# A change to a kernel

A Trainium2 kernel in raw Bass. Each change is traced through the code before it is run; then its result is given, and at the end why.

## The inputs

From the reference program:

~~~python
D_MODEL = 1024
BATCH = 1
SEQ = 256
DEPTH = 2
GRID_W = 64
CTX_LEN = 256
N_EVEN = (DEPTH + 1) // 2
N_ODD = DEPTH // 2
EPS = 1e-6
GLA_HEADS = 4
GLA_DK = D_MODEL // 16
GLA_DV = D_MODEL // 8
GLA_RANK = 16
GLA_TAU = 16.0
GLA_CHUNK = 64
ML_HEADS = 4
ML_D = D_MODEL // 8
ML_CONV = 3
ML_CHUNK = 64
D_INNER = 2 * D_MODEL
SSD_HEADDIM = 64
SSD_HEADS = D_INNER // SSD_HEADDIM
SSD_GROUPS = 4
SSD_HPG = SSD_HEADS // SSD_GROUPS
SSD_STATE = 128
SSD_CONV = 3
SSD_CHUNK = 128
D_FF = 2816
FFN_CONV = 3
GLA_QK = GLA_HEADS * GLA_DK
GLA_V = GLA_HEADS * GLA_DV
ML_W = ML_HEADS * ML_D
EVEN_SIZES = (GLA_QK, GLA_QK, GLA_V, GLA_V, ML_W, ML_W, ML_W, ML_W, 4 * ML_HEADS)
EVEN_IN = sum(EVEN_SIZES)
SSD_BC = SSD_GROUPS * SSD_STATE
SSD_CONV_CH = D_INNER + 2 * SSD_BC
ODD_SIZES = (D_INNER, SSD_CONV_CH, 2 * SSD_HEADS)
ODD_IN = sum(ODD_SIZES)
DEPTH_2 = 1
HEAD_DIM = 64
BRANCH_WIDTH = D_MODEL // 2
N_BRANCHES = 4
Q_BLOCK = 128
FOX_HEADS = BRANCH_WIDTH // HEAD_DIM
LRU_BLOCKS = 8
def setup_inputs(seed=0):
    out = dict(first_inputs(seed))
    for name, value in second_inputs(seed + 1).items():
        if name != "x":
            out[name + "_2"] = value
    return out
def setup_inputs(seed=0):
    import zlib
    import numpy as np
    out = dict(_drawn_inputs(seed))
    spreads = {}
    factors = {'norm_ffn_g': 2.996,
     'ffn_conv_b': 6.872,
     'gla_ab': 7.436,
     'ml_conv_b': 8.0,
     'gla_norm_g': 7.282,
     'ml_norm_g': 3.371,
     'ssd_conv_b': 6.172,
     'ssd_d': 6.419,
     'ssd_norm_g': 3.463,
     'b_forget_2': 21.368,
     'qn_a_2': 8.0,
     'kn_a_2': 8.0,
     'conv_b_2': 5.325,
     'b_rg_a_2': 180.331,
     'b_rg_x_2': 62.397,
     'qn_c_2': 8.0,
     'kn_c_2': 8.0,
     'cmp_pos_2': 29.034,
     'ln_v_g_2': 7.893,
     'b_spatial_2': 2.904}
    for name, (base, spread) in spreads.items():
        noise = np.random.default_rng([zlib.crc32(name.encode()), seed]).standard_normal(out[name].shape)
        drawn = base * np.exp(spread * noise) if base else spread * noise
        out[name] = jnp.asarray(drawn.astype(out[name].dtype))
    for name, factor in factors.items():
        out[name] = (out[name] * factor).astype(out[name].dtype)
    return out
~~~

## The kernel

This version passes the check below. Parts that the changes do not touch are left out, as marked.

~~~python
from contextlib import ExitStack, contextmanager
import numpy as np
import concourse.bass as bass
from concourse import mybir
F32 = mybir.dt.float32
F32R = mybir.dt.float32r
BF16 = mybir.dt.bfloat16
I32 = mybir.dt.int32
ALU = mybir.AluOpType
ACT = mybir.ActivationFunctionType
AX = mybir.AxisListType
P = 128
D = 1024
KD = D // P
CTX, LAT = 256, 256
T = CTX + LAT
TT = T // P
LT = LAT // P
# ... lines 19 to 28 left out
SH, SP, SN, SG = 32, 64, 128, 4
SI = SH * SP
KI = SI // P
HD = 64
NH = 8
BW = 512
KB = BW // P
CB, CS = 32, 16
NC = (LAT - CB) // CS + 1
BANKS = 8
TPB = 8
# ... lines 40 to 42 left out
LAST_TICK = 1 << 20
LOG_EXP = "natural_log_exp_and_others"
# ... lines 45 to 51 stand in the diff
for _name, _count in SEGMENTS:
    FIRST_TILE[_name], N_TILES[_name] = _n, _count
# ... lines 54 to 56 left out
def blocks_of(name):
    first = FIRST_TILE[name] // TPB
    return list(range(first, first + N_TILES[name] // TPB))
# ... lines 60 to 73 left out
MOD_EVEN = 44
# ... lines 75 to 86 left out
COLUMNS = [
# ... lines 88 to 100 left out
class Count:
    def __init__(self, sem):
        self.sem, self.base, self.total = sem, 0, 0
    def up(self, n=1):
        self.total += n
        return self.sem, n
    def at(self, n):
        return self.sem, self.base + n
    def now(self):
        return self.sem, self.total
class Kit:
    def __init__(self, nc, ctx, dram):
# ... lines 113 to 115 left out
        def sb(name, shape, dtype=F32):
            return ctx.enter_context(nc.sbuf_tensor(name, shape, dtype))
# ... lines 118 to 124 left out
        self.ident = sb("identity", [P, P])
        self.ones = sb("ones", [P, P])
        self.tri_f = sb("tri_f", [P, P])
        self.tri_b = sb("tri_b", [P, P])
        self.small = sb("small", [P, 8])
        self.bank = ctx.enter_context(nc.psum_tensor("banks", [P, BANKS, 512], F32))
# ... lines 131 to 147 left out
        self.free = list(self.pool)
        self.issued = 0
    def col(self, name, i=0, n=1, rows=slice(0, P)):
        return self.cols[rows, COL[name] + i:COL[name] + i + n]
    def counts(self, n):
        return [self.free.pop() for _ in range(n)]
# ... lines 154 to 156 left out
        self.free = list(self.pool)
# ... lines 158 to 191 left out
    def __init__(self, eng, step):
        self.eng, self.step = eng, step
# ... lines 194 to 197 left out
    link(act.activation(out, total, ACT.Ln, bias=eps, scale=scale))
    return act.activation(out, out, ACT.Exp, scale=-0.5)
# ... lines 200 to 204 left out
    def __init__(self, out, tile, a, start, stop, ends, n=1, moving=False):
        self.out, self.tile, self.a, self.start, self.stop, self.ends = out, tile, a, start, stop, ends
        self.n, self.moving = n, moving
class Item:
    def __init__(self, products, empty, on="act", conv=None):
        self.products, self.empty, self.on, self.conv, self.of_posts = products, empty, on, conv, False
class Conv:
    def __init__(self, n, centre, bias, taps, finish, post=None):
        self.n, self.centre, self.bias, self.taps, self.finish, self.post = n, centre, bias, taps, finish, post
def tile_products(tile, nk, a, n):
    return [Product(lambda o: o[:, 0:n], tile + k, a(k), k == 0, k == nk - 1, (tile + k) % TPB == TPB - 1)
            for k in range(nk)]
def token_products(K, tile, width_h, tokens, width, cols=None):
    n = -(-width // P)
    groups = [[] for _ in tokens]
    for k in range(KD):
        t = tile + k * n
        for i, tok in enumerate(tokens):
            ends = i == len(tokens) - 1 and (t + n) % TPB == 0
# ... lines 224 to 235 stand in the diff
    items = [it for r in rounds for it in r]
    free = {"act": free_act, "dve": free_dve}
# ... lines 238 to 243 left out
    beside.free = free
# ... lines 245 to 252 left out
    first = items[0].products[0].tile // TPB
# ... lines 254 to 283 left out
        K.release[PLACE[PRODUCT_BLOCKS[g]]] = K.low_done.now()
# ... lines 285 to 287 left out
    K.last_place = last_place
    if mods:
        mods[0].plan(mods[1])
# ... lines 291 to 297 stand in the diff
                        q = e + j - banks
                        pe.wait_ge(*free[items[q].on].at(rank[q]))
                for k in range(len(r[0].products)):
                    for j, it in enumerate(r):
                        p = it.products[k]
# ... lines 303 to 308 stand in the diff
                        if b > seen:
                            seen = b
                            if plain:
                                wait_loaded(K, pe, PLACE[first + b])
                            else:
                                pe.wait_ge(*K.parts_ready[PART[first + b]])
# ... lines 315 to 344 left out
        def high_part(act, g):
# ... lines 346 to 349 left out
            act.activation(w_hi[:, g % PARTS, :], K.ring[:, place % RING, :], ACT.Copy).then_inc(*K.high_done.up())
# ... lines 351 to 515 left out
class Beside:
    def __init__(self):
        self.open = {}
    def borrow(self, rows, finished):
        pass
    def sync(self, sync):
        pass
    def gpsimd(self, pool):
        pass
    def tensor(self, pe, item):
        pass
    def scalar(self, act, item, emptied):
        pass
    def vector(self, dve, item, emptied):
        pass
    def steps(self, name, eng):
        return iter(())
    def half(self, name, eng, tick):
        if name not in self.open:
            steps = self.steps(name, eng)
            self.open[name] = [next(steps, None), steps]
        state = self.open[name]
        while state[0] is not None and state[0] <= tick:
            state[0] = next(state[1], None)
class Modulator:
    def __init__(self, K, cond):
        self.K, self.cond = K, cond
        self.unread = K.take(D, dtype=BF16)
        self.turned = K.take(KD, 2)
        self.planned = K.mod_done.total
# ... lines 546 to 561 left out
        K, j = self.K, b - FIRST_TILE["mod0"] // TPB
# ... lines 563 to 569 left out
        K = self.K
        dve.wait_ge(*K.silued.now())
        layer, j = divmod(b - FIRST_TILE["mod0"] // TPB, 48)
# ... lines 573 to 579 left out
        K = self.K
# ... lines 581 to 585 left out
        K = self.K
        dve.wait_ge(*K.mod_done.now())
        first = FIRST_TILE["mod0"] // TPB
        for layer in range(2):
# ... lines 590 to 619 left out
def residual_items(K, segment, nk, a, t0, gate):
    items = []
    for n in range(KD):
        def empty(dve, link, bank, n=n):
            for a, b, which in REGIONS:
                if a < t0:
                    continue
                xs, ps = K.x[:, n, a:b], bank[:, a - t0:b - t0]
                if gate is None:
                    ins = dve.tensor_tensor(xs, ps, xs, ALU.add)
                else:
                    ins = dve.scalar_tensor_tensor(xs, ps, gate(n, which), xs, ALU.mult, ALU.add)
            return ins
        items.append([Item(tile_products(FIRST_TILE[segment] + n * nk, nk, a, T - t0), empty, "dve")])
    return items
class Normalise:
    def __init__(self, K, t0, gain, shift_scale=None, rows=None, rstd=None, plain=None):
        self.rows, self.known, self.plain = rows, rstd, plain
        self.K, self.t0, self.gain, self.shift_scale, self.n = K, t0, gain, shift_scale, KD
    def take(self, rows):
        K, self.width = self.K, T - self.t0
# ... lines 641 to 644 left out
        self.rooted, self.scaled, self.normed, self.whole, self.high, self.ready, self.scalar_step = K.counts(7)
# ... lines 646 to 652 left out
        K = self.K
# ... lines 654 to 658 left out
        K, t0 = self.K, self.t0
# ... lines 660 to 666 left out
        layer, shift, _scale = self.shift_scale
# ... lines 668 to 686 left out
        K = self.K
# ... lines 688 to 694 left out
        K = self.K
# ... lines 696 to 718 left out
    def __init__(self, K, t0, beside=True, first=0):
        Beside.__init__(self)
        self.first = first
        self.K, self.t0, self.beside = K, t0, beside
        self.squared, self.added, self.summed = K.counts(3)
        if not first:
            self.place([K.take(T - t0) for _ in range(3 if beside else 2)])
# ... lines 726 to 748 left out
        self.before = emptied
# ... lines 750 to 768 left out
    def __init__(self, K, pairs, make=None):
        self.K, self.pairs, self.make, self.n = K, pairs, make, len(pairs)
# ... lines 771 to 792 left out
    rooted, scalar_step, normed = K.counts(3)
    with K.scope():
        rstd = K.take(T - t0)
# ... lines 796 to 816 left out
    filled, loads, tokens, ones, rooted = K.counts(5)
    sums = SumSquares(K, 0, False)
    on_tensor, blocks = blocks_of("mod0")[:MOD_PE], blocks_of("mod0")[MOD_PE:MOD_FIRST]
# ... lines 820 to 871 left out
    def __init__(self, hi, lo):
        self.hi, self.lo = hi, lo
# ... lines 874 to 879 left out
def feed_forward(K, layer, t0, mods=None):
    n = T - t0
    with K.scope():
        gated_hi, gated_lo = K.take(KF, n, dtype=F32R), K.take(KF, n, dtype=F32R)
        first = FIRST_TILE[f"up{layer}"]
        plain = first // TPB in PLAIN
        with K.scope() if plain else K.activations(KD * n):
            rounds = []
# ... lines 888 to 898 left out
            down = residual_items(K, f"down{layer}", KF, lambda k: (gated_hi[:, k, :], gated_lo[:, k, :]), t0,
                                  lambda m, which: K.mod[:, layer, 40 + m, which:which + 1])
            for r in down:
# ... lines 902 to 908 stand in the diff
    with K.activations(KD * T):
        parts = Split(K, [(f[name][:, j, :], *K.h_parts(T, base + j))
# ... lines 911 to 917 stand in the diff
    f["mq"], f["mk"] = K.take(4, T), K.take(4, T)
    f["gv"], f["mv"], f["mo"] = K.take(TT, GW), K.take(TT, MH, MD + 1), K.take(TT, GW)
    f["low"], f["li"], f["lf"] = K.take(T), K.take(T), K.take(T)
    return f
def even_projection(K, f, modulator, a2, gate_buffers):
    rounds, tile = [], FIRST_TILE["even_in"]
    gla = GlaSteps(K, f, a2, gate_buffers)
    def h(k):
        return K.h_parts(T, k)
    def one(empty, conv=None):
# ... lines 928 to 930 left out
    def put(dest, func, scale=1.0, after=None):
        def empty(act, bank):
            if after is not None:
                act.wait_ge(*after())
            return act.activation(dest, bank[0:dest.shape[0], :], func, scale=scale)
# ... lines 936 to 942 left out
        rounds.append([Item(g, empty(i)) for i, g in enumerate(groups)])
        tile += 4 * KD
    one(biased(f["low"], 49, "low_one"))
    for name, scale in (("gq", GK ** -0.5), ("gk", 1.0)):
# ... lines 947 to 958 left out
    def value(i):
        def empty(act, bank):
            act.wait_ge(*gla.all_scored())
            return act.activation(f["mv"][:, i, :, 0:MD], bank.rearrange("p (h v) -> p h v", v=MD), ACT.Copy)
        return empty
    tokens(value)
    for j in range(4):
        one(put(f["gg"][:, j, :], ACT.Copy, after=gla.keys_ended))
# ... lines 967 to 973 stand in the diff
    DECAYS, DIAGONAL, LEVELS, SPACING = 6, 11, 13, 4
    SUMS, KEYS, STATES, OUTPUTS, END = 41, (44, 46), (48, 50, 52), (54, 56), 61
    N_INTERVALS = 2 * GLEVELS
    def __init__(self, K, f, a2, gate_buffers):
        Beside.__init__(self)
        self.K, self.f, self.a2 = K, f, a2
# ... lines 980 to 999 left out
        self.pool_step, self.scalar_step, self.vector_step = K.counts(3)
# ... lines 1001 to 1055 left out
        K, f, B = self.K, self.f, self.BANK
# ... lines 1057 to 1158 left out
        K, f, B = self.K, self.f, self.BANK
# ... lines 1160 to 1166 left out
        link(act.activation(e, e, ACT.Exp, scale=-1.0))
        act.activation(e, e, ACT.Ln, bias=K.small[:, 1:2], scale=1.0).then_inc(*self.logged.up())
# ... lines 1169 to 1204 left out
        K, f, B = self.K, self.f, self.BANK
# ... lines 1206 to 1312 left out
    def __init__(self, K, f, parts, gcol, ecol):
        self.K, self.parts, self.gcol, self.ecol = K, parts, gcol, ecol
        R = self.R
        self.li, self.lf = f["li"][0:R, :], f["lf"][0:R, :]
        (self.step_a, self.step_v, self.logged, self.cleared, self.ems, self.floored, self.turned,
         self.kept) = K.counts(8)
# ... lines 1319 to 1327 left out
        link(act.activation(e, e, ACT.Exp, scale=-1.0))
        act.activation(e, e, ACT.Ln, bias=self.K.small[0:self.R, 1:2], scale=1.0).then_inc(*self.logged.up())
# ... lines 1330 to 1351 left out
        act.activation(self.em, self.em, ACT.Exp, scale=-1.0).then_inc(*self.floored.up())
    def turn(self, pe, g_bank, e_bank):
        pe.wait_ge(*self.floored.at(1))
        R = self.R
        for c in range(TT):
            pe.transpose(g_bank[:, c * R:c * R + R], self.li[:, c * P:c * P + P], self.K.ident[0:R, 0:R])
            mm = pe.transpose(e_bank[:, c * R:c * R + R], self.em[:, c * P:c * P + P], self.K.ident[0:R, 0:R])
        mm.then_inc(*self.turned.up())
# ... lines 1360 to 1363 left out
def mlstm(K, f, parts, gcol, ecol):
# ... lines 1365 to 1371 left out
    raised, scored, kept, eased, exped, weighted, made, unit_done, picks, vector_step = K.counts(10)
# ... lines 1373 to 1499 left out
    gatedh, squared, rooted, scaled, turned, vector_step = K.counts(6)
    squares = W[:, 0:2, :, :].rearrange("p u s t -> p (u s t)").rearrange("p (i v) -> p i v", v=MD)
    ss, rt = K.take(TT, MH), K.take(TT, MH)
    with nc.Block() as block:
        @block.vector
        def _(dve):
            link = Link(dve, vector_step)
            dve.tensor_tensor(hacc, hacc, f["mo"], ALU.mult).then_inc(*gatedh.up())
            dve.wait_ge(*rooted.at(1))
            link(dve.reciprocal(rt, rt))
            for c in range(TT):
                v = hacc[:, c, :].rearrange("p (h v) -> p h v", v=MD)
                dve.tensor_tensor(v, v, last(rt[:, c, :], MD), ALU.mult).then_inc(*scaled.up())
# ... lines 1513 to 1518 left out
        def _(act):
# ... lines 1520 to 1526 left out
            act.activation(rt, ss, ACT.Sqrt, bias=K.small[:, 0:1], scale=1.0 / MD).then_inc(*rooted.up())
        @block.tensor
        def _(pe):
            for c in range(TT):
                pe.wait_ge(*scaled.at(c + 1))
# ... lines 1532 to 1552 left out
def odd_mixer(K, mods):
    with K.scope():
        zs, xl, xc = K.take(KI, LAT), K.take(KI, LAT), K.take(KI, CTX)
        bt, ct, dcol = K.take(SG, T), K.take(SG, LAT), K.take(4, 64)
        rows = K.take(LAT, dtype=F32R), K.take(LAT, dtype=F32R)
# ... lines 1558 to 1560 left out
        with K.scope():
            normed = ssd_latent(K, xl, zs, bt, ct, dcol, rows, state)
        with K.activations(KI * LAT):
# ... lines 1564 to 1570 stand in the diff
    rounds = [[Item(tile_products(tile, KD, lambda k: K.h_parts(T, k), T),
                    lambda act, bank: act.activation(steps.dt, bank[0:64, :], ACT.Identity,
                                                     bias=K.col("ssd_dt_b", rows=slice(0, 64)), scale=1.0))]]
# ... lines 1574 to 1583 left out
        rounds.append([Item(tile_products(tile, KD, lambda k, n=n: K.h_parts(T, k, T - n, T), n), None, "act", conv)])
        tile += KD
    for c in range(KI):
        rounds.append([Item(tile_products(tile, KD, lambda k: K.h_parts(T, k, CTX, T), LAT),
# ... lines 1588 to 1594 stand in the diff
    BANK = 4
    DT, CHAIN, DECAYS, READY, TURN, COLUMNS, KEYS, GROUPS, SPACING = 6, 8, 27, 30, 34, 36, 48, 50, 4
    def __init__(self, K, xc, bt, dcol, rows, state):
        Beside.__init__(self)
        self.K, self.xc, self.bt, self.dcol, self.rows, self.state = K, xc, bt, dcol, rows, state
        self.R = R = slice(0, 64)
        self.dt, self.cum, self.e, self.t, self.w, self.w2 = (K.take(T)[R, :] for _ in range(6))
        self.wend, self.source, self.enter = (K.take(LAT)[R, :] for _ in range(3))
        self.acol = K.take(2)[R, :]
        self.keys, self.wx = K.take(LT, SG, SN), K.take(2, LT, 512)
        (self.exped, self.summed, self.decayed, self.ready, self.turned, self.placed, self.keys_turned, self.keys_kept,
         self.x_turned, self.weighted, self.states, self.kept, self.scalar_step, self.vector_step) = K.counts(14)
# ... lines 1607 to 1616 left out
        K, B = self.K, self.BANK
# ... lines 1618 to 1652 left out
        K, e = self.K, self.e
# ... lines 1654 to 1659 left out
        act.activation(e, e, ACT.Exp, scale=-1.0).then_inc(*self.exped.up())
# ... lines 1661 to 1663 left out
        act.activation(self.wend, self.wend, ACT.Exp, scale=-1.0)
# ... lines 1665 to 1681 left out
        K = self.K
# ... lines 1683 to 1731 left out
    ident, ahead = K.take(P, dtype=BF16), K.take(2, 2, P, dtype=BF16)
    rstd = zs[:, 0:SG, :]
    (spreads, enters, exped, weighted, scaled, used, picks, scored, masked, turned, kept, added, squared, summed, logged,
     vector_step) = K.counts(16)
# ... lines 1736 to 1749 left out
            def turn(g, s):
                if s:
                    pe.wait_ge(*kept.at(2 * g + 1))
                else:
                    pe.wait_ge(*masked.at(g + 1))
                for i in range(4):
                    mm = pe.transpose(K.bank[:, SIDE, i * P:i * P + P], xl[:, 4 * g + i, s * P:s * P + P], K.ident[:])
                mm.then_inc(*turned.up())
# ... lines 1758 to 1942 left out
    def __init__(self, K):
        self.K = K
        self.rg, self.spatial, self.spatial_b, self.ln = K.take(2, KB, P), K.take(8, P), K.take(P), K.take(BW)
    def load(self, sync):
        K = self.K
# ... lines 1948 to 1951 left out
def project2(K, f):
    first = FIRST_TILE["in2"]
    rounds, tile, item_of, item = [], first, {}, 0
# ... lines 1955 to 1957 left out
    def token_round(name, width, func):
        nonlocal tile, item
        groups = token_products(K, tile, LAT, range(LT), width)
        rounds.append([Item(g, lambda act, bank, i=i: act.activation(f[name][:, i, :], bank[:, 0:width], func))
                       for i, g in enumerate(groups)])
        tile += -(-width // P) * KD
        item_of[name] = item
# ... lines 1965 to 1977 stand in the diff
        item_of[name] = item
# ... lines 1979 to 1983 left out
            tile += KD
# ... lines 1985 to 1991 stand in the diff
    def take(self, *shape):
        n = int(np.prod(shape))
        piece, self.rest = self.rest[:, 0:n], self.rest[:, n:]
        if len(shape) == 1:
            return piece
# ... lines 1997 to 2006 stand in the diff
    def sync(self, sync):
        self.sparse.sync(sync)
# ... lines 2009 to 2018 left out
    def vector(self, dve, item, emptied):
        self.sparse.vector(dve, item, emptied)
        self.side.vector(dve, item - self.SIDE_BEGIN, emptied)
        for name, branch in (("ga", self.attention.forgetting), ("gb", self.side.xc), ("gc", self.attention.selected),
                             ("gd", self.f["ud"])):
            j = item - self.item_of[name]
            if 0 <= j < KB:
                dve.wait_ge(*emptied)
                if name == "ga":
                    dve.wait_ge(*self.attention.stored.at(j + 1))
                if name == "gc":
                    dve.wait_ge(*self.attention.stored.at(KB + j + 1))
                if name == "gd":
                    dve.wait_ge(*self.side.taken.at(j + 1))
# ... lines 2033 to 2043 stand in the diff
        self.pairs = [(0, j) for j in range(KB)] + [(branch, j) for j in range(KB) for branch in (1, 2)]
        self.prob, self.turned_p = K.take(2, 3 * P), K.take(2, 3 * P)
        self.forgetting, self.selected = K.take(KB, LAT), K.take(KB, LAT)
        self.top, self.sums = K.take(2, LT, 2), K.take(2, LT, 2)
        self.ident, self.ahead = K.take(P, dtype=BF16), K.take(2, P, dtype=BF16)
        self.flat = self.ahead.rearrange("p b t -> p (b t)")
        (self.masks, self.scored, self.negated, self.exped, self.normed, self.turned, self.kept, self.used, self.stored,
         self.vector_step) = K.counts(10)
# ... lines 2052 to 2064 left out
        at = P * (branch - 1) + j // 2 * HD
        return self.f["vs"][:, s, at:at + HD]
    def tensor_steps(self, pe):
        K, f, n = self.K, self.f, len(self.pairs)
        def score(p):
# ... lines 2070 to 2072 left out
            else:
                pe.wait_ge(*self.sparse.scaled.at(4))
                pe.wait_ge(*self.sparse.summed_up.at(1))
                pe.wait_ge(*self.sparse.kept.at(1))
# ... lines 2077 to 2091 left out
        def turn(p, e):
            if e == 0:
                pe.wait_ge(*self.normed.at(p + 1))
            if 2 * p + e:
                pe.wait_ge(*self.kept.at(2 * p + e))
            for i in range(3):
                mm = pe.transpose(K.bank[:, self.TURN, i * P:i * P + P], self.prob[:, e, i * P:i * P + P], K.ident[:])
            mm.then_inc(*self.turned.up())
        def weigh(p):
# ... lines 2101 to 2104 left out
            if p == 0:
                pe.wait_ge(*self.free["act"].at(self.item_of["vd"]))
            if begins and p:
                pe.wait_ge(*self.stored.at(p if not branch else KB + j))
# ... lines 2109 to 2113 left out
            if branch == 2:
                for t in range(LT):
                    mm = pe.matmul(K.bank[:, self.OUT, t * P:t * P + P],
                                   self.sparse.vblk[:, j // 2, j % 2 * 2:j % 2 * 2 + 2, :].rearrange("p j v -> p (j v)"),
                                   self.sparse.turned_p[:, t, j // 2, :], start=False, stop=t == LT - 1)
            mm.then_inc(*self.used.up())
# ... lines 2120 to 2134 stand in the diff
        def keep(p, e):
            act.wait_ge(*self.turned.at(2 * p + e + 1))
            if p:
                act.wait_ge(*self.used.at(p))
            act.activation(self.turned_p[:, e, :], K.bank[:, self.TURN, 0:3 * P], ACT.Copy).then_inc(*self.kept.up())
# ... lines 2140 to 2146 stand in the diff
                act.wait_ge(*self.negated.at(p + 1))
                if p:
                    act.wait_ge(*self.turned.at(2 * p))
                for e in range(2):
                    for t, cols in enumerate((slice(0, P), slice(P, 3 * P))):
                        ins = act.activation(self.prob[:, e, cols], K.bank[:, self.SCORE + e, cols], ACT.Exp,
                                             bias=self.top[:, p % 2, t, e:e + 1], scale=HD ** -0.5,
# ... lines 2154 to 2157 left out
    def vector_steps(self, dve):
        K, f, n = self.K, self.f, len(self.pairs)
# ... lines 2160 to 2172 left out
        for p in range(n + 1):
            at = self.BEGIN + self.SPACING * p
            if p < n:
# ... lines 2176 to 2186 left out
                if branch:
                    link(dve.tensor_tensor(sums, sums, f["gate"][:, :, NH * branch + 2 * j:NH * branch + 2 * j + 2], ALU.mult))
                for e in range(2):
                    for t, cols in enumerate((slice(0, P), slice(P, 3 * P))):
# ... lines 2191 to 2197 stand in the diff
    SLOT = 32
    SETS = (("qc", "qn_c"), ("kd", "kn_c"), ("qa", "qn_a"), ("ka", "kn_a"))
    SQUARE, SUM, ROOT, SCALE, SPACING = 5, 7, 9, 11, 4
# ... lines 2201 to 2210 stand in the diff
        self.w1, self.w2 = scratch.take(2, CB // 2, P), scratch.take(2, P)
        self.tb, self.swapped = scratch.take(2, CB // 2, 2, NC), scratch.take(2, LAT)
        self.hid_t, self.hid, self.sums = K.take(2, P), K.take(4, NC), K.take(LT, NH)
        self.kn, self.krt, self.ksq = K.take(2, NC), K.take(2, NC), K.take(2, NC)
        self.vblk = K.take(2, 4, HD)
        self.mask, self.neg = K.take(LT, NC), K.take(LT, NC)
        self.prob, self.peak = K.take(LT, NH, S), K.take(LT, NH)
        self.live = self.prob[:, :, :, 0:NC]
        self.turned_p = K.take(LT, 2, P)
        self.e, self.one = f["mg"][0:8, 28, :], f["mg"][0:8, 29, :]
        (self.heads, self.masked, self.squared, self.summed, self.rooted, self.scaled, self.swaps, self.posed,
# ... lines 2222 to 2228 stand in the diff
        sync.dma_start(self.w2, K.dram["cmp_w2"]).then_inc(*K.cmp_loaded.up(16))
# ... lines 2230 to 2245 left out
    def tensor(self, pe, item):
        K, f, S, u = self.K, self.f, self.SLOT, item
        i = self.set_at(u, self.SUM)
        if i is not None:
# ... lines 2250 to 2252 left out
            if i:
                pe.wait_ge(*self.rooted.at(i))
# ... lines 2255 to 2266 left out
        if u == self.TURN_HIDDEN:
# ... lines 2268 to 2271 left out
            mm.then_inc(*self.hid_turned.up())
        if u == self.KEYS:
            pe.wait_ge(*self.hid_kept.at(1))
# ... lines 2275 to 2282 left out
        if u == self.KEY_SUM:
            pe.wait_ge(*self.key_squared.at(1))
# ... lines 2285 to 2293 stand in the diff
                    mm = pe.matmul(K.bank[:, 4 + 2 * t + h % 2, (h // 2) * S:(h // 2) * S + NC],
# ... lines 2295 to 2303 left out
    def scalar(self, act, item, emptied):
        K, f, u = self.K, self.f, item
        i = self.set_at(u, self.ROOT)
        if i is not None:
            act.wait_ge(*self.summed.at(i + 1))
            if i:
                act.wait_ge(*self.scaled.at(i))
# ... lines 2311 to 2314 left out
        if u == self.SWAP:
            act.wait_ge(*emptied)
# ... lines 2317 to 2320 left out
        if u == self.FORGET:
            act.wait_ge(*emptied)
            link, e = Link(act, self.scalar_step), self.e
            act.preload_act_table_set(LOG_EXP)
# ... lines 2325 to 2330 stand in the diff
                act.activation(self.hid_t[0:2 * NC, i, :], K.bank[0:2 * NC, 6 + i, 0:P], ACT.Silu).then_inc(
                    *self.silued.up())
        if u == self.KEEP_HIDDEN:
            act.wait_ge(*self.hid_turned.at(1))
            act.activation(self.hid.rearrange("p g c -> p (g c)"), K.bank[:, 6, 0:4 * NC], ACT.Copy).then_inc(
# ... lines 2336 to 2356 left out
        K, f = self.K, self.f
# ... lines 2358 to 2366 left out
    def vector(self, dve, item, emptied):
        K, f, S, u = self.K, self.f, self.SLOT, item
# ... lines 2369 to 2371 left out
        if i is not None:
            dve.wait_ge(*emptied)
# ... lines 2374 to 2378 left out
        if i is not None:
            name, gain = self.SETS[i]
            dve.wait_ge(*self.rooted.at(i + 1))
            dve.scalar_tensor_tensor(f[name], f[name], K.col(gain), self.rt, ALU.mult, ALU.mult).then_inc(*self.scaled.up())
        if u == self.OWN:
            dve.wait_ge(*emptied)
# ... lines 2385 to 2409 left out
        if u == self.SHIFT:
            dve.wait_ge(*self.scored.at(1))
            dve.wait_ge(*self.placed.at(1))
            for t in range(LT):
# ... lines 2414 to 2417 left out
                link(dve.tensor_reduce(peak[:, t, :], live[:, t, :, :], AX.X, ALU.max))
# ... lines 2419 to 2425 stand in the diff
                link(dve.reciprocal(sums[:, t, :], sums[:, t, :]))
                link(dve.tensor_tensor(sums[:, t, :], sums[:, t, :], f["gate"][:, t, 0:NH], ALU.mult))
# ... lines 2428 to 2430 left out
class SideBranches:
    W, BANK = 4, 3
    CONV, GATES, SPACING = 1, 4, 4
    SOFTPLUS, CENTRE, SQUARE, MASK, NORM = 5, 6, 8, 10, 11
    DECAYS, EXPS, SQUARES, ROOT, INPUT, SCAN = 18, 19, 20, 21, 23, 24
    MIX, TAKE, MIX_SPACING = 20, 21, 3
    def __init__(self, K, f, side, scratch):
        self.K, self.f, self.side = K, f, side
        self.r, self.ig, self.m, self.a = scratch
        self.xc, self.halves = K.take(KB, LAT), K.take(2, KB)
        self.squares = self.a.rearrange("p a t -> p (a t)").rearrange("p (t w) -> p t w", t=LT)
        self.sp, self.mean, self.var = K.take(5, KB), K.take(LT), K.take(LT)
        (self.centred, self.conved, self.gated, self.sigmoided, self.absed, self.decays, self.exped, self.tanhed,
         self.scaled, self.rooted) = K.counts(10)
        self.middled, self.squared, self.deviated, self.normed, self.mixed, self.taken, self.scanned, self.halved = K.counts(8)
        self.vector_step, self.scalar_step = K.counts(2)
    def tensor(self, pe, u):
        K, f = self.K, self.f
# ... lines 2449 to 2459 left out
        if 0 <= j < KB and not rest:
            if j:
                pe.wait_ge(*self.taken.at(j))
            else:
                pe.wait_ge(*self.sigmoided.at(KB))
# ... lines 2465 to 2475 left out
    def scalar(self, act, u, emptied):
        K, f = self.K, self.f
# ... lines 2478 to 2480 left out
        if u == 0:
            act.wait_ge(*emptied)
# ... lines 2483 to 2508 left out
    def vector(self, dve, u, emptied):
        K, f = self.K, self.f
# ... lines 2511 to 2541 left out
        if u == self.SQUARES:
            dve.wait_ge(*self.tanhed.at(1))
            link(dve.tensor_tensor(xc, a, a, ALU.mult))
            dve.scalar_tensor_tensor(m, xc, 1.0, m, ALU.add, ALU.mult).then_inc(*self.scaled.up())
        if u == self.INPUT:
            dve.wait_ge(*self.rooted.at(1))
# ... lines 2548 to 2575 left out
def merge(K, f, out):
    nc = K.nc
    branches = ("ga", "gb", "gc", "gd")
    with K.activations(4 * KB * LAT):
        parts = Split(K, [(f[name][:, j, :], *K.h_parts(LAT, 4 * b + j))
                          for b, name in enumerate(branches) for j in range(KB)])
        tmp, total = K.take(LAT), K.take(LAT)
        merged_hi, merged_lo = K.take(KD, LAT, dtype=F32R), K.take(KD, LAT, dtype=F32R)
        first = FIRST_TILE["branch2"]
        rounds = []
        for n in range(KD):
            for b in range(4):
                def empty(dve, link, bank, n=n, b=b):
                    tanh = f["mg"][:, b * KD + n, :]
                    if b == 0:
                        return dve.scalar_tensor_tensor(total, tanh, 1.0, bank[:, 0:LAT], ALU.add, ALU.mult)
                    link(dve.scalar_tensor_tensor(tmp, tanh, 1.0, bank[:, 0:LAT], ALU.add, ALU.mult))
                    ins = dve.tensor_tensor(total, total, tmp, ALU.add)
                    if b == 3:
                        link(ins)
                        link(dve.tensor_scalar(merged_hi[:, n, :], total, 0.5, None, ALU.mult))
                        ins = dve.scalar_tensor_tensor(merged_lo[:, n, :], total, 0.5, merged_hi[:, n, :].bitcast(F32),
                                                       ALU.mult, ALU.subtract)
                    return ins
# ... lines 2600 to 2606 stand in the diff
        def _(sync):
            sync.dma_start(out, K.x[:, :, CTX:T]).then_inc(*stored.up(16))
            sync.wait_ge(*stored.at(16))
    K.stage_end()
def build(nc, dram, out):
    with ExitStack() as ctx:
        K = Kit(nc, ctx, dram)
        modulator = Modulator(K, K.take(2, D))
# ... lines 2615 to 2631 left out
def feature_tiles(w):
    k, n = w.shape
    return w.reshape(k // P, P, n // P, P).transpose(2, 0, 1, 3).reshape(-1, P, P)
def token_tiles(w):
    k, n = w.shape
    return w.reshape(k // P, P, n // P, P).transpose(0, 2, 1, 3).reshape(-1, P, P)
def widened(w):
    return np.concatenate([w, np.zeros((w.shape[0], P - w.shape[1]), w.dtype)], axis=1)
def rows_to_partitions(w):
    return w.reshape(-1, P, w.shape[1]).transpose(1, 0, 2)
def lay_out(v):
    f32 = np.float32
    parts = {}
# ... lines 2645 to 2650 left out
        up = v["ffn_w_up"][l]
# ... lines 2652 to 2655 left out
    gq, gk, gv, gg, mq, mk, mv, mo, mg = np.split(w, np.cumsum([256, 256, 512, 512, 512, 512, 512, 512]), axis=1)
# ... lines 2657 to 2671 left out
    names = ["qa", "ka", "va", "fa", "ga", "xb", "gb", "qc", "kc", "vc", "ks", "vs", "kw", "vw", "gate", "gc", "ud", "vd",
             "gd", "mg"]
    sizes = [BW, BW, BW, NH, BW, BW, BW, BW] + [128] * 6 + [24] + [BW] * 4 + [4096]
# ... lines 2675 to 2683 stand in the diff
    parts["branch2"] = [wb.reshape(-1, P, P)]
    parts["out2"] = [feature_tiles(v["w_out_2"][0])]
# ... lines 2686 to 2692 left out
        return np.concatenate([feature_columns(t) for t in w], axis=1)
# ... lines 2694 to 2728 left out
    for gate, name in enumerate(("w_rg_a_2", "w_rg_x_2")):
# ... lines 2730 to 2745 left out
def kernel(**inputs):
# ... lines 2747 to 2750 left out
    dram = {name: nc.dram_tensor("in_" + name, a.shape, F32, kind="ExternalInput").ap() for name, a in laid.items()}
# ... lines 2752 to 2756 left out
~~~

## The check

Each version is built for the chip and then run in the instruction-level simulator with its race detector on. The run must end, and the outputs must be finite and agree with the reference within bounds. A version can fail by a data race, a semaphore race, a deadlock, NaN or inf, wrong values, a read of memory that it has not written, or a refusal by the build. The simulator fills memory that was never written with NaN and refuses most reads of bytes that still belong to an earlier tile.

## Change 1, to the kernel above

~~~diff
--- before.py
+++ after.py
@@ -45,7 +45,7 @@
 SEGMENTS = [
     ("mod0", 48 * KD), ("mod1", 48 * KD), ("even_in", 31 * KD), ("even_out", 8 * 8), ("up0", 2 * KF * KD),
     ("down0", 8 * KF), ("ssd_in", 41 * KD), ("ssd_out", 8 * KI), ("up1", 2 * KF * KD), ("down1", 8 * KF),
-    ("in2", 86 * KD), ("branch2", 8 * 4 * KB), ("out2", 8 * KD),
+    ("in2", 85 * KD), ("branch2", 8 * 4 * KB), ("out2", 8 * KD),
 ]
 FIRST_TILE, N_TILES = {}, {}
 _n = 0
@@ -224,12 +224,12 @@
             groups[i].append(Product(lambda o: o[:, 0:width], t, K.h_parts(width_h, k, tok * P, tok * P + P),
                                      k == 0, k == KD - 1, ends, width / P, True))
     return groups
-def run_products(K, rounds, mods=None, prepare=None, beside=None, banks=BANKS, acc_slots=8):
+def run_products(K, rounds, mods=None, prepare=None, beside=None, banks=BANKS, acc_slots=8, fill=(0, 0)):
     with K.scope():
-        _run_products(K, rounds, mods, prepare, beside or Beside(), banks, acc_slots)
+        _run_products(K, rounds, mods, prepare, beside or Beside(), banks, acc_slots, fill)
 def first_together(rounds, n=TOGETHER):
     return [[it for r in rounds[:n] for it in r]] + rounds[n:]
-def _run_products(K, rounds, mods, prepare, beside, banks, acc_slots):
+def _run_products(K, rounds, mods, prepare, beside, banks, acc_slots, fill):
     nc = K.nc
     free_act, free_dve, tapped, finished, multiplied, cast, posted, vector_step = K.counts(8)
     w_hi, w_lo = K.w_hi, K.w_lo
@@ -291,7 +291,11 @@
     with nc.Block() as block:
         @block.tensor
         def _(pe):
+            def idle(n, bank):
+                for _ in range(n):
+                    pe.matmul(K.bank[:, bank, 0:P], K.ident[:], K.tri_f[:], start=True, stop=True)
             e, seen, posts_seen = 0, -1, False
+            idle(fill[0], 0)
             for r in rounds:
                 for j in range(len(r)):
                     if e + j >= banks:
@@ -303,6 +307,8 @@
                         if prepare and j == 0 and e * len(it.products) + k < prepare.n:
                             pe.wait_ge(*prepare.ready.at(e * len(it.products) + k + 1))
                         if it.of_posts and not posts_seen:
+                            if j == 0 and k == 0:
+                                idle(fill[1], e % banks)
                             pe.wait_ge(*posted.at(k + 1))
                         b = p.tile // TPB - first
                         plain = first + b in PLAIN
@@ -902,7 +908,7 @@
                 r[0].of_posts = True
             run_products(K, first_together(rounds) + down, mods,
                          Normalise(K, t0, f"ffn_g{layer}", (layer, 24, 32), plain=h),
-                         SumSquares(K, t0, first=len(rounds)), BANKS - 1)
+                         SumSquares(K, t0, first=len(rounds)), BANKS - 1, fill=(11, 0) if layer else (14, 22))
 def even_mixer(K, f, gates, modulator):
     with K.scope():
         mlstm(K, f, *gates)
@@ -911,7 +917,8 @@
                           for name, base in (("gg", 0), ("mq", 4)) for j in range(4)])
         run_products(K, first_together(residual_items(K, "even_out", KD, lambda k: K.h_parts(T, k), 0,
                                                       lambda m, which: K.mod[:, 0, 16 + m, which:which + 1])),
-                     (modulator, blocks_of("mod0")[MOD_EVEN:]), prepare=parts, beside=SumSquares(K, 0), banks=BANKS - 1)
+                     (modulator, blocks_of("mod0")[MOD_EVEN:]), prepare=parts, beside=SumSquares(K, 0), banks=BANKS - 1,
+                     fill=(8, 0))
 def even_features(K):
     f = {}
     f["gq"], f["gk"], f["gg"] = K.take(2, T), K.take(2, T), K.take(4, T)
@@ -967,7 +974,7 @@
     tokens(lambda i: put(f["mo"][:, i, :], ACT.Sigmoid, after=gla.outputs_made))
     rows = [f[name][:, j, :] for name in ("mq", "mk") for j in range(4)] + [f["lf"], f["li"]]
     run_products(K, first_together(rounds), (modulator, blocks_of("mod0")[MOD_FIRST:MOD_EVEN]),
-                 Normalise(K, 0, "mix_g0", (0, 0, 8), rows, rstd=f["lf"]), gla, banks=4, acc_slots=4)
+                 Normalise(K, 0, "mix_g0", (0, 0, 8), rows, rstd=f["lf"]), gla, banks=4, acc_slots=4, fill=(24, 0))
 CHUNK_ORDER = ([0, 1, 2, 3], [1, 0, 3, 2])
 class GlaSteps(Beside):
     BANK = 4
@@ -1564,7 +1571,7 @@
             parts = Split(K, [(xl[:, c, :], *K.h_parts(LAT, c)) for c in range(KI)], normed)
             run_products(K, residual_items(K, "ssd_out", KI, lambda k: K.h_parts(LAT, k), CTX,
                                            lambda m, which: K.mod[:, 1, 16 + m, which:which + 1]), prepare=parts,
-                         beside=SumSquares(K, CTX), banks=BANKS - 1)
+                         beside=SumSquares(K, CTX), banks=BANKS - 1, fill=(8, 0))
 def ssd_projection(K, zs, xl, xc, bt, ct, dcol, rows, state, mods):
     tile = FIRST_TILE["ssd_in"]
     steps = SsdSteps(K, xc, bt, dcol, rows, state)
@@ -1588,7 +1595,7 @@
                             lambda act, bank, c=c: act.activation(zs[:, c, :], bank[:, 0:LAT], ACT.Silu))])
         tile += KD
     run_products(K, first_together(rounds), mods, prepare=Normalise(K, 0, "mix_g1", (1, 0, 8)), beside=steps, banks=4,
-                 acc_slots=SSD_ACC)
+                 acc_slots=SSD_ACC, fill=(16, 0))
 SSD_ACC = 6
 WEND, SOURCE = 0, 2
 class SsdSteps(Beside):
@@ -1965,13 +1972,14 @@
         item += LT
     for name, n, func in IN2:
         if name == "ud":
-            rounds.append([Item(tile_products(tile, KD, h, LAT),
-                                lambda act, bank: act.activation(f["fa"][0:8, :], bank[0:8, 0:LAT], ACT.Identity,
-                                                                 bias=K.col("b_forget", rows=slice(0, 8)), scale=1.0))])
+            def empty(act, bank):
+                act.activation(f["fa"][32:56, :], bank[32:56, 0:LAT], ACT.Copy)
+                return act.activation(f["fa"][0:8, :], bank[0:8, 0:LAT], ACT.Identity,
+                                      bias=K.col("b_forget", rows=slice(0, 8)), scale=1.0)
+            rounds.append([Item(tile_products(tile, KD, h, LAT), empty)])
             tile += KD
             item_of["fa"] = item
             item += 1
-            token_round("gate", 24, ACT.Sigmoid)
             token_round("va", BW, ACT.Copy)
             token_round("vs", 256, ACT.Copy)
             token_round("vd", BW, ACT.Gelu)
@@ -1985,7 +1993,7 @@
         item += n
     spare = [f[name][:, j, :] for name in ("ga", "gb", "gc") for j in range(KB)]
     run_products(K, first_together(rounds), prepare=Normalise(K, CTX, "norm2", None, spare),
-                 beside=HybridSteps(K, f, item_of), banks=3)
+                 beside=HybridSteps(K, f, item_of), banks=3, fill=(8, 0))
 class Scratch:
     def __init__(self, tiles):
         self.rest = tiles.rearrange("p a t -> p (a t)")
@@ -1997,10 +2005,10 @@
         names = [f"d{i}" for i in range(len(shape))]
         return piece.rearrange(f"p ({' '.join(names)}) -> p {' '.join(names)}", **dict(zip(names, shape)))
 class HybridSteps(Beside):
-    SIDE_BEGIN, SIDE_LOAD = 32, 20
+    SIDE_BEGIN, SIDE_LOAD = 30, 18
     def __init__(self, K, f, item_of):
         Beside.__init__(self)
-        self.sparse = SparseSteps(K, f, Scratch(f["mg"][:, 0:24, :]))
+        self.sparse = SparseSteps(K, f, item_of, Scratch(f["mg"][:, 0:24, :]))
         self.attention = AttentionSteps(K, f, item_of, self.sparse)
         self.side = SideBranches(K, f, SideWeights(K), [f[name] for name in ("ga", "gb", "gc", "gd")])
         self.f, self.item_of = f, item_of
@@ -2033,11 +2041,11 @@
                 gate = self.f[name][:, j, :]
                 dve.tensor_tensor(gate, gate, branch[:, j, :], ALU.mult)
     def steps(self, name, eng):
-        self.attention.free = self.free
+        self.attention.free = self.sparse.free = self.free
         return {"tensor": self.attention.tensor_steps, "scalar": self.attention.scalar_steps,
                 "vector": self.attention.vector_steps, "gpsimd": self.attention.no_steps}[name](eng)
 class AttentionSteps:
-    BEGIN, SPACING = 62, 7
+    BEGIN, SPACING = 58, 7
     SCORE, TURN, OUT = 4, 6, 7
     def __init__(self, K, f, item_of, sparse):
         self.K, self.f, self.item_of, self.sparse = K, f, item_of, sparse
@@ -2120,15 +2128,15 @@
         for p in range(n + 1):
             at = self.BEGIN + self.SPACING * p
             yield at
-            if p:
-                turn(p - 1, 1)
             if p < n:
                 score(p)
             if p:
-                yield at + 3
+                yield at + 1
+                turn(p - 1, 1)
+                yield at + 4
                 weigh(p - 1)
             if p < n:
-                yield at + 5
+                yield at + 6
                 turn(p, 0)
     def scalar_steps(self, act):
         K, n = self.K, len(self.pairs)
@@ -2140,7 +2148,7 @@
         for p in range(n + 1):
             at = self.BEGIN + self.SPACING * p
             if p:
-                yield at + 1
+                yield at + 2
                 keep(p - 1, 1)
             if p < n:
                 yield at + 2
@@ -2191,7 +2199,7 @@
                         ins = dve.tensor_scalar(self.prob[:, e, cols], self.prob[:, e, cols], sums[:, t, e:e + 1], None, ALU.mult)
                 ins.then_inc(*self.normed.up())
             if p:
-                yield at + 4
+                yield at + 5
                 store(p - 1)
 NEG = 1e30
 class SparseSteps:
@@ -2201,10 +2209,10 @@
     SWAP, OWN, SWAPPED = 2, 3, 6
     HIDDEN, SILU, TURN_HIDDEN, KEEP_HIDDEN = (8, 9), 11, 12, 13
     KEYS, KEY_SQUARE, VALUES, KEY_SUM, KEY_ROOT, KEY_SCALE = 15, 16, 16, 18, 19, 21
-    FORGET, FORGET_SUM = 23, 25
-    SCORES, SHIFT, EXP, WEIGH, TURN, KEEP = 23, 24, 25, 27, 28, 29
-    def __init__(self, K, f, scratch):
-        self.K, self.f = K, f
+    FORGET, FORGET_SUM, TURN_GATE, GATE, GATE_BANK = 23, 25, 24, 25, 3
+    SCORES, SHIFT, EXP, WEIGH, TURN, KEEP = 22, 23, 24, 26, 27, 27
+    def __init__(self, K, f, item_of, scratch):
+        self.K, self.f, self.item_of = K, f, item_of
         S = self.SLOT
         self.sq, self.rt = f["mg"][:, 28:32, :], f["mg"][:, 24:28, :]
         self.head_ones = K.take(P)
@@ -2222,7 +2230,7 @@
          self.logged, self.hidden, self.silued, self.keyed, self.key_squared, self.key_summed, self.key_rooted,
          self.normed) = K.counts(16)
         (self.valued, self.placed, self.scored, self.shifted, self.exped, self.ready, self.turned, self.kept, self.summed_up,
-         self.vector_step, self.scalar_step, self.pool_step, self.hid_turned, self.hid_kept) = K.counts(14)
+         self.vector_step, self.scalar_step, self.pool_step, self.hid_turned, self.hid_kept, self.gate_turned, self.gate_kept) = K.counts(16)
     def sync(self, sync):
         K = self.K
         sync.dma_start(self.w1, K.dram["cmp_w1"]).then_inc(*K.cmp_loaded.up(16))
@@ -2285,9 +2293,16 @@
             pe.wait_ge(*self.placed.at(1))
             pe.matmul(K.bank[:, 6, 2 * P:2 * P + 2 * NC], self.head_ones, self.ksq.rearrange("p g c -> p (g c)"), start=True,
                       stop=True).then_inc(*self.key_summed.up())
+        if u == self.TURN_GATE:
+            pe.wait_ge(*self.free["act"].at(self.item_of["fa"] + 1))
+            for t in range(LT):
+                mm = pe.transpose(K.bank[:, self.GATE_BANK, t * 24:t * 24 + 24], f["fa"][32:56, t * P:t * P + P],
+                                  K.ident[32:56, 32:56])
+            mm.then_inc(*self.gate_turned.up())
         if u == self.SCORES:
             pe.wait_ge(*self.normed.at(1))
-            pe.wait_ge(*self.scaled.at(len(self.SETS)))
+            pe.wait_ge(*self.scaled.at(1))
+            pe.wait_ge(*self.rooted.at(len(self.SETS)))
             for t in range(LT):
                 for h in range(NH):
                     r = slice(HD * (h % 2), HD * (h % 2) + HD)
@@ -2325,6 +2340,10 @@
             link(act.activation(e, f["fa"][0:8, :], ACT.Abs))
             link(act.activation(e, e, ACT.Exp, scale=-1.0))
             act.activation(e, e, ACT.Ln, bias=K.small[0:8, 1:2], scale=1.0).then_inc(*self.logged.up())
+        if u == self.GATE:
+            act.wait_ge(*self.gate_turned.at(1))
+            act.activation(f["gate"].rearrange("p t g -> p (t g)"), K.bank[:, self.GATE_BANK, 0:LT * 24],
+                           ACT.Sigmoid).then_inc(*self.gate_kept.up())
         if u == self.SILU:
             for i in range(2):
                 act.wait_ge(*self.hidden.at(i + 1))
@@ -2419,7 +2438,7 @@
                 dve.tensor_tensor(live[:, t, :, :], live[:, t, :, :], last(peak[:, t, :], NC),
                                   ALU.subtract).then_inc(*self.shifted.up())
         if u == self.WEIGH:
-            dve.wait_ge(*emptied)
+            dve.wait_ge(*self.gate_kept.at(1))
             for t in range(LT):
                 dve.wait_ge(*self.exped.at(t + 1))
                 link(dve.tensor_reduce(sums[:, t, :], live[:, t, :, :], AX.X, ALU.add))
@@ -2600,7 +2619,8 @@
                 rounds.append([Item(tile_products(first + (n * 4 + b) * KB, KB,
                                                   lambda k, b=b: K.h_parts(LAT, 4 * b + k), LAT), empty, "dve")])
         run_products(K, rounds, prepare=parts)
-        run_products(K, residual_items(K, "out2", KD, lambda k: (merged_hi[:, k, :], merged_lo[:, k, :]), CTX, None))
+        run_products(K, residual_items(K, "out2", KD, lambda k: (merged_hi[:, k, :], merged_lo[:, k, :]), CTX, None),
+                     fill=(22, 0))
     (stored,) = K.counts(1)
     with nc.Block() as block:
         @block.sync
@@ -2675,9 +2695,10 @@
     z = dict(zip(names, np.split(w, np.cumsum(sizes)[:-1], axis=1)))
     z["kd"] = np.concatenate([z[n][:, g * HD:g * HD + HD] for n in ("ks", "kw") for g in (0, 0, 1, 1)], axis=1)
     parts["in2"] = []
+    forget = np.concatenate([z["fa"], np.zeros((D, 32 - NH), f32), z["gate"]], axis=1)
     for name, n, _func in IN2:
         if name == "ud":
-            parts["in2"] += [feature_tiles(widened(z["fa"])), token_tiles(widened(z["gate"])), token_tiles(z["va"]),
+            parts["in2"] += [feature_tiles(widened(forget)), token_tiles(z["va"]),
                              token_tiles(np.concatenate([z["vs"], z["vw"]], axis=1)), token_tiles(z["vd"])]
         parts["in2"].append(feature_tiles(z[name]))
     wb = v["w_branch_2"][0].reshape(4, KB, P, KD, P).transpose(3, 0, 1, 2, 4)
~~~

### Trace

1. The hunks, in order.
   - SEGMENTS: "in2" goes from 86*KD to 85*KD tiles.
   - run_products takes `fill`. `idle(n, bank)` issues fp32 matmuls of `K.ident` and `K.tri_f` into columns 0:128 of a bank, before item 0 in bank 0 and before the first `of_posts` product in bank `e % banks`.
   - fill is (14,22) or (11,0) for the feed-forwards, (8,0) for even_out, ssd_out and in2, (24,0) for even_in, (16,0) for ssd_in and (22,0) for out2.
   - project2: the gate token round goes. The "fa" item also copies rows 32:56.
   - HybridSteps and AttentionSteps: SIDE_BEGIN 32 to 30, SIDE_LOAD 20 to 18, BEGIN 62 to 58.
   - Attention: `score(p)` now precedes `turn(p - 1, 1)`, and some ticks move by one.
   - SparseSteps: TURN_GATE 24, GATE 25, GATE_BANK 3, SCORES to KEEP earlier, two more semaphores, changed waits at SCORES and WEIGH.
   - lay_out: `forget` packs fa, zeros and gate.

2. Tile count. kc and vc give 2 feature tiles; qc, kd, qa, ka 16; xb 4; fa 1; va, vs, vd 4+2+4; ud 4; ga to gd 16; mg 32. That is 85, and the old gate tile made 86. One feature tile is KD = 8 tiles, one block, so whole blocks remain. Closed by the sum.

3. Packing. `np.zeros((D, 32 - NH), f32)` puts 24 columns after 8, so gate stands in columns 32 to 55 of 56, and `widened` pads to 128. The feature product gives bank rows 0:8 and 32:56. The copy reads `bank[32:56, 0:LAT]` into `f["fa"][32:56, :]`; both start on a quadrant. The take of fa is unprinted, but `self.li, self.lf = f["li"][0:R, :], ...` and `K.take(T)[R, :]` show that takes span all partitions.

4. Does one increment cover both ACT writes of that item? Only the second activation is returned. The Trainium skill's PSUM page makes ScalarE's queue strict FIFO, and a semaphore on the second instruction follows its completion. PE's read of rows 32:56 after that increment relies on in-order completion of two ACT instructions. Both stand in one queue, so the second cannot finish first on a pipelined engine.

5. TURN_GATE. PE waits `self.free["act"].at(self.item_of["fa"] + 1)`. The IN2 order is unprinted. With kc, vc and the sets first (SQUARE 5, spacing 4, gives last items 5, 9, 13, 17) and xb next, fa is item 22; with xb later it is 18. FORGET at 23 already reads fa, so fa is at most 23. PE at 24 therefore waits on an item whose products are issued. The count assumes every item before is on ACT, as `free["act"].at(self.item_of["vd"])` also assumes. No cycle.

6. Are the transposes legal? Input `f["fa"][32:56, t*P:...]` is [24,128], and identity `[32:56, 32:56]` is 24 square at the same partition start and is a true identity. Output is 128 partitions by 24 fp32 columns at 0 and 24 of bank 3. GATE reads 0:48 into `f["gate"]` [P, 2, 24]. Layout agrees with the reads `f["gate"][:, t, 0:NH]`.

7. Who else uses bank 3? Product banks are 0 to 2 and attention has 4 to 7. SideBranches has BANK 3, with GATES at u = 4, item 34. ACT's read comes at item 25; PE at item 34 has waited for the emptying of item 31 (`free[...]`, banks=3), which ACT issues after GATE in the same queue. Ordered.

8. SCORES at 22. It waits `normed.at(1)`, `scaled.at(1)` and `rooted.at(4)`. qc is SETS[0], so scaled 1 covers the operand. Scores write banks 4 to 7, where the sums of squares presumably lay; their reader is ACT's root, and set 3's ROOT is 9+12 = 21, covered by rooted 4. normed is KEY_SCALE on DVE at 21. The SCALE of set 3 falls on 23, ahead of SHIFT in `vector`, and touches ka only. Attention's first score keeps `scaled.at(4)`. FORGET's `e` lies on sq's tile 28, last read by PE at item 19, behind summed and rooted.

9. WEIGH at 26 drops `emptied` for `gate_kept.at(1)`. The removed wait guarded only gate, now written by GATE at 25. Later reads of gate by attention are on DVE behind this same wait. Chain: PE 24, ACT 25, DVE 26, PE TURN 27, ACT KEEP 27. Can KEEP in the same item as TURN lock? ACT 27 waits PE 27, which waits `ready` from DVE 26, which needs ACT 24 and 25. Nothing there needs ACT past 27 on printed lines; the cast scheduling is left out.

10. Attention order, p = 1: PE score(1), turn(0,1), weigh(0), turn(1,0). turn(0,1) waits `kept.at(1)`, made by ACT earlier. ACT keep(0,1) waits turned 2, then exp(1) waits `turned.at(2)`, set by turn(0,1). score(1) writes banks 4 and 5 while turn uses 6. Its own wait is partly left out, but it can only concern pair 0's reads, finished before turn(0,0). At p = 12 there is no score, and turn(11,1) and weigh(11) remain. No cycle.

11. Does the DVE meet its own `stored` wait? Ticks are evidently two per item. store(p-1) is at 58+7p+5: pair 3 at tick 91, item 45; the last pair at 58+84+5 = 147, item 73. mg must precede ga, since ga at 33 would need stored 1 from item 35. Then mg is 33–64, ga 65–68, gc 73–76. gc j=3 at item 76 needs stored 8 from tick 147. Met beforehand.

12. Fillers. Is bank 0 still being read when a Block begins? The mlstm tail begins a Block with `dve.tensor_tensor(hacc, hacc, f["mo"], ...)` and no wait, and Blocks are likely ordered apart. Feed-forward's preserved sums would be in bank 7 (BANKS - 1 product banks). The second filler comes after the `free` waits for bank e % banks, and the product's `start` at k = 0 then clears the bits and overwrites, as the Trainium skill's PSUM page states for a first matmul. tri_f's writer is unprinted; it is a Kit constant, like ident. Both are [128,128] fp32.

13. Semaphores: SparseSteps draws 32 instead of 30. Pool size is left out.

14. Weighing: no fault found. The riskiest new access is the bank 3 gate transpose and its ACT read, closed by `gate_turned`, `gate_kept` and the free wait before item 34. Unprinted residue is the semaphore pool and cast schedule. The forecast is a pass.

Verdict before the run: it passes the check (chance of passing: 82 in 100).

### Result

The version passed the check. It also gave the right result on a Trainium2 chip.

## Why change 1 passed

A near version deadlocked:

~~~text
DeadlockException: Deadlock detected!
simulate(): machine quiescent with 43 timeline(s) still parked — deadlock:
  core 0 I-14708: parked on SemWait { wait: SyncWait { sync_type: semaphore, id: 190, ant_name: Some("stage_signal74"), wait_mode: sem_ge_imm, wait_value: Some(151), wait_reg: None }, receive_overhead_ns: 29 }
  core 0 I-16643: parked on SemWait { wait: SyncWait { sync_type: semaphore, id: 107, ant_name: Some("weights_low_done"), wait_mode: sem_ge_imm, wait_value: Some(211), wait_reg: None }, receive_overhead_ns: 0 }
[cut]
~~~

From that version to this one:

~~~diff
--- before.py
+++ after.py
@@ -2302,5 +2302,6 @@
         if u == self.SCORES:
             pe.wait_ge(*self.normed.at(1))
-            pe.wait_ge(*self.scaled.at(len(self.SETS)))
+            pe.wait_ge(*self.scaled.at(1))
+            pe.wait_ge(*self.rooted.at(len(self.SETS)))
             for t in range(LT):
                 for h in range(NH):
~~~

The riskiest spot is SCORES, moved from 23 to 22. With SCALE = 11, spacing 4, the SCALE of set 3 (ka) comes on Vector at item 11 + 12 = 23. The near version kept `scaled.at(len(self.SETS))`, so at item 22 PE waited for the fourth `scaled`, a Vector step one item later.

PE issues in order. If anything before that Vector step needs PE work after SCORES, neither moves. The run deadlocked, and only this wait differs. The message names `weights_low_done` at 211 and `stage_signal74` at 151 but no engines. Likely Vector's low-part work stalls and loads wait behind it; the lines that place it are left out.

Two waits replace it. Set 0 is `("qc", "qn_c")`, so `scaled.at(1)` covers the query, if SCORES reads `qc`, as is likely; its operand lines are left out. `rooted.at(len(self.SETS))` comes from ACT at item 9 + 12 = 21, and covers the last root's read of its sums before SCORES writes banks 4 to 7. That those sums lie there is likely; their lines are left out. In the kernel before, SCORES and the last SCALE both stood at 23, and SHIFT, which needs `scored`, came later. Attention's score still waits `scaled.at(4)`. The rule comes from the code.

The trace in hindsight. The forecast was right. Step 8 decided it: it recounted the last SCALE at 23 against SCORES at 22, the root at 21, and named set 0 as the operand. It stopped short of the cycle that the old wait would close, which the near version shows. 

Among the steps resting on left-out lines or a guess: 3 on the shape of fa, 5 and 11 on the order of IN2 and two ticks per item, 7 on ACT's order of emptying and GATE, 8 on the query operand and the banks of the sums, 9 on the cast schedule, 10 on the score's own wait, 12 on the Block boundary, 13 on the pool size. The passing run settles the pool size and the cast schedule as far as this program goes.

To carry over. When a step on an in-order engine is moved to an earlier item, recompute for each of its waits the item at which the other engine makes that increment, and check that a narrower wait still covers every operand and bank it touches.
